# A change to a kernel

A Trainium2 kernel in raw Bass. Each change is traced through the code before it is run; then its result is given, and at the end why.

## The inputs

From the reference program:

~~~python
D_MODEL = 1024
BATCH = 1
SEQ = 256
DEPTH = 2
D_FF = 2816
CONV_K = 4
SSM_EXPAND = 2
SSM_INNER = SSM_EXPAND * D_MODEL
SSM_HEAD_DIM = 64
SSM_HEADS = SSM_INNER // SSM_HEAD_DIM
SSM_GROUPS = 4
SSM_STATE = 128
SSM_CONV_DIM = SSM_INNER + 2 * SSM_GROUPS * SSM_STATE
SSM_CHUNK = 128
DN_HEADS = 8
DN_HEAD_K = 128
DN_HEAD_V = 128
DN_K_DIM = DN_HEADS * DN_HEAD_K
DN_V_DIM = DN_HEADS * DN_HEAD_V
DN_CONV_DIM = 2 * DN_K_DIM + DN_V_DIM
DN_CHUNK = 64
IN_SPLIT_SIZES = (SSM_INNER, SSM_CONV_DIM, SSM_HEADS,
                  DN_CONV_DIM, DN_V_DIM, DN_HEADS, DN_HEADS,
                  D_MODEL, D_MODEL)
IN_DIM = sum(IN_SPLIT_SIZES)
EPS = 1e-6
HEAD_DIM = 64
N_HEADS_MOBA = 6
N_HEADS_MLA = 4
N_HEADS_FOX = 6
MOBA_BLOCK = 256
MOBA_TOPK = 3
MOBA_Q_BLOCK = 32
Q_BLOCK = 128
MLA_Q_RANK = 256
MLA_KV_RANK = 128
MLA_NOPE_DIM = 64
MLA_ROPE_DIM = 32
MLA_V_DIM = 64
MLA_QK_DIM = MLA_NOPE_DIM + MLA_ROPE_DIM
ROPE_THETA = 10000.0
T5_BUCKETS = 32
T5_MAX_DIST = 1024
def setup_inputs(seed=0):
    out = dict(first_inputs(seed))
    for name, value in second_inputs(seed + 1).items():
        if name != "x":
            out[name + "_2"] = value
    return out
def setup_inputs(seed=0):
    import zlib
    import numpy as np
    out = dict(_drawn_inputs(seed))
    spreads = {}
    factors = {'dn_norm': 4.252, 'ffn2_norm': 3.655, 'conv_b_2': 4.938, 'ssm_norm': 3.075}
    for name, (base, spread) in spreads.items():
        noise = np.random.default_rng([zlib.crc32(name.encode()), seed]).standard_normal(out[name].shape)
        drawn = base * np.exp(spread * noise) if base else spread * noise
        out[name] = __import__('jax').numpy.asarray(drawn.astype(out[name].dtype))
    for name, factor in factors.items():
        out[name] = (out[name] * factor).astype(out[name].dtype)
    return out
~~~

## The kernel

This version passes the check below. Parts that the changes do not touch are left out, as marked.

~~~python
from contextlib import ExitStack
from dataclasses import dataclass
import numpy as np
import concourse.bass as bass
from concourse import mybir
F32 = mybir.dt.float32
F32R = mybir.dt.float32r
ALU = mybir.AluOpType
FN = mybir.ActivationFunctionType
AX_X = mybir.AxisListType.X
P = 128
S = 256
# ... lines 13 to 19 left out
SI, SG, SH, SP, SN = 2048, 4, 32, 64, 128
HG = SH // SG
SCONV = SI + 2 * SG * SN
DH, DK = 8, 128
# ... lines 24 to 33 left out
AH, MH, XH_, HD = 6, 4, 6, 64
QR, KVR, ROPE = 256, 128, 32
QKD = 96
# ... lines 37 to 50 left out
PAR2, NPAR2 = table([("mix_pre", ND), ("mix_post", ND), ("ffn_pre", ND), ("ffn_post", ND), ("b_f", 1),
                     ("q_norm", QR // P), ("kv_norm", 1), ("cw", KC2 * 2 * NF), ("cb", 2 * NF)])
# ... lines 53 to 63 left out
        self.sem = k.ctx.enter_context(k.nc.semaphore(name))
        self.place = {step: i + 1 for i, step in enumerate(steps)}
        self.told = 0
    def on(self, rnd, step):
        return rnd * len(self.place) + self.place[step]
    def one(self, rnd, step):
        self.told += 1
        assert self.told == self.on(rnd, step), (self.sem, rnd, step, self.told)
        return 1
# ... lines 73 to 108 left out
def wide(mask, n, width=P):
    return mask.unsqueeze(1).to_broadcast([P, n, width])
# ... lines 111 to 117 left out
DELTA_PE = ("turned", "kk", "qk", "ut", "mp1", "mt1", "mu1", "mp2", "mt2", "mu2", "mp3", "mt3",
# ... lines 119 to 125 left out
class Memory:
    def __init__(self, nc):
        self.nc, self.at = nc, 2048
    def put(self, name, shape, dt=F32, past=0):
        n = 4
        for s in shape[1:]:
            n *= s
        unit = 1024 if n >= 1024 else 64
        self.at = -(-(self.at - past) // unit) * unit + past
        t = self.nc.alloc_sbuf_tensor_at(name, shape, dt, offset=self.at)
        self.at += -(-n // 32) * 32
        assert self.at <= 228160, (name, self.at)
        return t
class Kernel:
    def __init__(self, nc, ctx, io):
        self.nc, self.ctx, self.io, self.layer = nc, ctx, io, 0
        self.psum = ctx.enter_context(nc.psum_tensor("psum", [P, 8, 512], F32))
        sem = lambda name: ctx.enter_context(nc.semaphore(name))
# ... lines 144 to 154 left out
        self.rows_act, self.rows_dve = line("rows_act", ("eg", "dec")), line("rows_dve", ("gaps", "clamped"))
        self.bias_line_out, self.bias_in, self.stored = sem("bias_line_out"), sem("bias_in"), sem("out_stored")
        self.io_pe = line("turned_pe", ("x0", "x1", "x2", "x3", "out0", "out1"))
        self.io_dve = line("turned_dve", ("h0", "h1", "h2", "h3", "out0", "out1"))
        self.norm_act, self.norm_dve = line("norm_act", NORM_ACT), line("norm_dve", NORM_DVE)
        self.norm_pe = line("norm_pe", ("summed",))
        self.added = line("added", ("b0", "b1", "b2", "b3"))
        self.ffn_act, self.ffn_dve = line("ffn_act", ("gate", "hi")), line("ffn_dve", ("gs", "us", "mult", "lo"))
        self.conv_act, self.silu_act = line("conv_act", ("tap0", "tap1")), line("silu_act", ("out",))
        self.conv_dve = line("conv_dve", ("pad", "a0", "b0", "a1", "b1", "a2", "b2"))
        self.cgate_act, self.cup_act = line("cgate_act", ("tap0", "tap1")), line("cup_act", ("tap0", "tap1"))
        self.cgate_dve = line("cgate_dve", ("pad", "a0", "b0", "a1", "b1"))
# ... lines 167 to 180 stand in the diff
                                            "both2", "lo2", "d3", "both3", "lo3"))
        self.merge_act = line("merge_act", ("hi0", "hi1", "hi2", "hi3"))
        self.bias_pe, self.bias_dve = line("bias_pe", ("line", "flip")), line("bias_dve", ("copy", "neg"))
        self.bias_act = line("bias_act", ("t5",))
        self.qn_act, self.qn_dve = line("qn_act", ("sq", "ln", "rs", "hi")), line("qn_dve", ("scaled", "lo"))
        self.kn_act, self.kn_dve = line("kn_act", ("sq", "ln", "rs", "hi")), line("kn_dve", ("scaled", "lo"))
        self.lat_pe = line("latent_pe", ("q_sum", "kv_sum", "rot", "va", "vf"))
        self.lat_act = line("latent_act", ("abs", "exp", "ln", "km", "vm", "qm"))
        self.lat_dve = line("latent_dve", ("fg", "f", "logf", "scan", "cum", "neg", "rq", "qcos", "ksin", "kcos",
                                           "qrot", "krot", "va", "vf"))
        self.att = [tuple(line(f"attend{side}_{e}", steps) for e, steps in (
            ("pe", ("scores", "turned", "out")), ("act", ("p0", "p1", "p2", "p3", "pt")),
# ... lines 193 to 195 left out
        self.fin_act, self.fin_dve = line("final_act", ("sq0", "sq1", "sq2", "sq3")), line(
            "final_dve", ("h0", "h1", "h2", "h3"))
# ... lines 198 to 205 left out
    def bank(self, i):
        return self.psum[:, i, :]
# ... lines 208 to 211 left out
    def rs(self, n=2):
        return self.scale[:, 0, :].unsqueeze(1).to_broadcast([P, n, S])
def layout(k):
    m = Memory(k.nc)
    k.h, k.tmp = m.put("h", [P, ND, S]), m.put("tmp", [P, ND, S])
    k.xh, k.xl = m.put("x_hi", [P, ND, S], F32R, 192), m.put("x_lo", [P, ND, S], F32R, 192)
    k.scale, k.ones = m.put("rs", [P, 2, S]), m.put("ones", [P, P])
    k.eps, k.con0, k.one_row = m.put("eps", [P, 2]), m.put("con0", [P, NCON0]), m.put("one_row", [XH_, S])
    k.pv, k.pv2 = m.put("pv", [P, L, NPAR1]), m.put("pv2", [P, L, NPAR2])
    k.gb, k.ub = m.put("gate", [P, 2, 2 * S]), m.put("up", [P, 2, 2 * S])
    k.raw = [m.put(f"raw{i}", [P, BLK]) for i in range(RING)]
    k.hi = [m.put(f"w_hi{i}", [P, BLK], F32R) for i in range(RING)]
    k.lo = [m.put(f"w_lo{i}", [P, BLK], F32R) for i in range(RING)]
    k.con1 = m.put("con1", [P, NCON1])
    k.act, k.up = k.gb[:, 0, :], k.ub[:, 0, :]
    base = m.at
    k.hid_h, k.hid_l = m.put("hid_hi", [P, NF, S], F32R, 192), m.put("hid_lo", [P, NF, S], F32R, 192)
# ... lines 229 to 235 stand in the diff
    k.qk = m.put("qk_scales", [P, 2 * DH, S], F32, 224)
    at = m.at = max(m.at, after_yd)
    k.qkv = m.put("qkv", [P, 3 * DH, S], F32, 192)
    work = m.at
    k.xbc = k.qkv
    m.at = at
    k.ys_h = m.put("ys_hi", [P, SI // P, S], F32R, 192)
    m.at = work
    k.zd = m.put("zd", [P, DH, S])
    k.dn = {n: m.put("dn_" + n, [P, c]) for n, c in (("un", 1024), ("qd", 1024), ("kbg", 1024), ("kdec", 1024),
                                                    ("vb", 1024), ("kk", 512), ("aqk", 512), ("km", 512),
                                                    ("eg", DH * S), ("dec", DH * P), ("beta", DH * P))}
    last = m.at
    m.at = work
    k.sm = {n: m.put("ssm_" + n, [P, c]) for n, c in (("w", 2048), ("cs", 1024), ("cb", 512), ("bt", 2 * P),
                                                      ("xd", 1024), ("xe", 512))}
    k.sm["state"] = k.act
    k.spread = [m.put(f"ssm_spread{i}", [P, HG * S]) for i in range(2)]
    k.gates = m.put("gates", [P, 2 * ND, S])
    last = m.at = max(m.at, last)
    k.hs, k.hd = m.put("heads_ssm", [SH, 5, S]), m.put("heads_dn", [DH, 6, S])
    m.at = last
    k.z = m.put("z", [P, SI // P, S], F32, 192)
    m.at = last
    k.ys_l = m.put("ys_lo", [P, SI // P, S], F32R, 192)
    m.at = work
    k.mg_h, k.mg_l = m.put("merged_hi", [P, ND, S], F32R, 160), m.put("merged_lo", [P, ND, S], F32R, 160)
    m.at = late
    k.con2, k.t5 = m.put("con2", [P, NCON2]), m.put("t5_bias", [P, AH, S + P])
    after = m.at
    k.cont, k.relb = m.put("con_t5", [P, NCONT]), m.put("rel_bias", [32, AH])
    k.line_, k.slid = m.put("bias_line", [AH, S + P]), m.put("bias_slid", [P, AH, S])
    m.at = base
    k.qm, k.km, k.kr = m.put("q_mla", [P, MH, S]), m.put("k_mla", [P, MH, S]), m.put("k_rope", [P, 2, S])
    k.va, k.vf, k.vm = m.put("v_moba", [P, 2, 3 * P]), m.put("v_fox", [P, 2, 3 * P]), m.put("v_mla", [P, 2, S])
    k.abuf = [[m.put(f"{n}{i}", shape) for n, shape in (("scores", [P, 2, S + P]), ("probs_t", [P, 2, S + P]),
                                                       ("softmax", [P, 3, 4]))] for i in range(2)]
    k.dec = m.put("decay", [XH_, 4, S])
    k.lat_h, k.lat_l = m.put("latent_hi", [P, 3, S], F32R), m.put("latent_lo", [P, 3, S], F32R)
    assert m.at <= late
    m.at = after
    k.pa, k.pf = m.put("proj_a", [P, 12, S]), m.put("proj_f", [P, 9, S])
    m.at = after
    k.pads, k.y = m.put("pads2", [P, 4, 2 + S]), m.put("sums", [P, ND, S])
    m.at = max(m.at, after + 21 * S * 4)
    k.oin_h, k.oin_l = m.put("heads_hi", [P, ND, S], F32R, 192), m.put("heads_lo", [P, ND, S], F32R, 192)
    k.att_out = k.tmp
def chunk_parts(w, l, row, n, col, cols=None):
    w = w[l:l + 1]
    if cols is None:
# ... lines 286 to 289 left out
    return [((lambda r, a=a: r[:, :].rearrange("p (c n) -> p c n", c=4)[:, :, a * P:a * P + P]),
             whole[:, :, cols[a]:cols[a] + P].rearrange("o (c p) n -> p (o c) n", p=P)) for a in range(2)]
# ... lines 292 to 295 left out
class Plan:
    def __init__(self, k):
        self.k, self.rounds = k, {}
    def unit(self, w, l, col, nk, src, kind, arg, line, step, cols=None):
# ... lines 300 to 305 left out
        for c in range(0, nk, 4):
            n = min(4, nk - c)
            out.append(Block(chunk_parts(w, l, c * P, n, col, cols), n * 256, u, (*src, c, n), c == 0, c + n == nk))
# ... lines 309 to 328 left out
def weight_plan(k, io):
    p = Plan(k)
    x, hid, ys, yd, mg = (k.xh, k.xl), (k.hid_h, k.hid_l), (k.ys_h, k.ys_l), (k.yd_h, k.yd_l), (k.mg_h, k.mg_l)
    def adds(name, w, l, nk, src, nxt, scale):
        p.run(name, [p.unit(w, l, 256 * n, nk, src, "add", (n, nxt, scale), k.added, f"b{n}") for n in range(4)])
# ... lines 334 to 351 left out
    for l in range(L):
        ffn("ffn1", l, ("mix_norm", l))
        w = io["w_in"]
        p.run(f"mix_a{l}", [p.unit(w, l, None, ND, x, "small", (l,), k.small_dve, "raw", (COL_DT, COL_B))]
# ... lines 356 to 424 left out
def act_split(k, w):
    nc, b = k.nc, w.split
    w.split += 1
    if b < len(k.blocks):
# ... lines 429 to 432 left out
        nc.scalar.copy(k.hi[b % RING][:, 0:n], k.raw[b % RING][:, 0:n]).then_inc(k.hi_made, 1)
def lo_split(k, w, eng, by):
    b = w.split
    w.split += 1
    if b < len(k.blocks) and k.lo_by[b] == by:
        n = k.blocks[b].width
        eng.wait_ge(k.hi_made, b + 1)
        eng.tensor_tensor(k.lo[b % RING][:, 0:n], k.raw[b % RING][:, 0:n], k.hi[b % RING][:, 0:n].bitcast(F32),
                          ALU.subtract).then_inc(k.lo_made[by], 1)
# ... lines 442 to 497 left out
def act_stream(k, w, name, side=None):
# ... lines 499 to 504 left out
def dve_stream(k, w, name, side=None):
# ... lines 506 to 577 left out
    bank = k.bank(u.bank)
# ... lines 579 to 614 left out
        ins = nc.scalar.activation(k.xh[:, c, :], k.h[:, c, :], FN.Copy, scale=gain(c))
# ... lines 616 to 621 left out
        ins = nc.vector.scalar_tensor_tensor(k.xl[:, c, :], k.h[:, c, :], gain(c), k.xh[:, c, :].bitcast(F32),
                                             ALU.mult, ALU.subtract)
# ... lines 624 to 644 left out
def act_rsqrt(k, a, n, out, sums, width):
    nc = k.nc
    nc.scalar.activation(out, sums, FN.Ln, scale=1.0 / width, bias=k.eps[:, 0:1]).then_inc(a.sem, a.one(n, "ln"))
    nc.scalar.wait_ge(a.sem, a.on(n, "ln"))
    nc.scalar.activation(out, out, FN.Exp, scale=-0.5).then_inc(a.sem, a.one(n, "rs"))
# ... lines 650 to 663 left out
def act_add(k, w, u):
    p, nxt, scale = u.arg
# ... lines 666 to 672 left out
def dve_add(k, w, u):
    nc, (p, nxt, scale), n = k.nc, u.arg, u.rnd
    hb = flat(k.h[:, two(p), :])
    nc.vector.wait_ge(k.mm_done, u.done)
    nc.vector.scalar_tensor_tensor(hb, k.bank(u.bank), scale, hb, ALU.mult, ALU.add).then_inc(
# ... lines 678 to 692 left out
def act_hidden(k, u):
    nc, a, d, n = k.nc, k.ffn_act, k.ffn_dve, u.rnd
    i = u.arg[1]
    nc.scalar.wait_ge(d.sem, d.on(n, "mult"))
    nc.scalar.copy(flat(k.hid_h[:, two(i), :]), k.ub[:, n % 2, :]).then_inc(a.sem, a.one(n, "hi"))
# ... lines 698 to 708 left out
def dve_hidden(k, u):
# ... lines 710 to 715 left out
    nc.vector.tensor_tensor(up, up, g, ALU.mult).then_inc(d.sem, d.one(n, "mult"))
    yield
    nc.vector.wait_ge(a.sem, a.on(n, "hi"))
    nc.vector.tensor_tensor(flat(k.hid_l[:, two(i), :]), up, flat(k.hid_h[:, two(i), :]).bitcast(F32),
                            ALU.subtract).then_inc(d.sem, d.one(n, "lo"))
# ... lines 721 to 724 left out
def taps_act(k, a, n, d, taps, weight, bias, pad, acc):
    nc = k.nc
    nc.scalar.wait_ge(d.sem, d.on(n, "pad"))
    for j in range(2):
        nc.scalar.activation(acc[:, j, :], pad[:, j, taps - 1:taps - 1 + S], FN.Identity, scale=weight(j, taps - 1),
                             bias=bias(j) if bias else 0.0).then_inc(a.sem, a.one(n, f"tap{j}"))
def pad_dve(k, d, u, n, taps, pad, before):
# ... lines 732 to 735 left out
    nc.vector.tensor_tensor(pad[:, :, taps - 1:taps - 1 + S], pair(k.bank(u.bank)), k.rs(), ALU.mult).then_inc(
        d.sem, d.one(n, "pad"))
# ... lines 738 to 753 left out
def act_conv(k, w, u):
    nc, n, (c, dst), l = k.nc, u.rnd, u.arg, k.layer
    weight = lambda j, t: k.pv[:, l, PAR1[u.kind][0] + 4 * (c + j) + t:PAR1[u.kind][0] + 4 * (c + j) + t + 1]
    bias = lambda j: k.pv[:, l, PAR1["ssm_cb"][0] + c + j:PAR1["ssm_cb"][0] + c + j + 1]
# ... lines 758 to 768 left out
def dve_conv(k, w, u):
# ... lines 770 to 775 left out
    pad_dve(k, k.conv_dve, u, n, 4, k.pad, 1)
    yield
    taps_dve(k, k.conv_act, k.conv_dve, n, 4, weight, k.pad, pair(k.bank(u.bank)))
# ... lines 779 to 816 left out
def small_views(k):
    raw = flat(k.tmp[0:SH, :, :])
    dt, la, ac, te, sc = (k.hs[:, i, :] for i in range(5))
    beta, g, eg, bg, ed, scd = (k.hd[:, i, :] for i in range(6))
    return (raw[:, 0:2 * S], raw[0:DH, 2 * S:3 * S], raw[0:DH, S:2 * S], dt, la, ac, te, sc, beta, g, eg, bg, ed, scd)
def act_softplus(k, n, x, scratch, line, step, names):
# ... lines 823 to 826 left out
    nc.scalar.activation(scratch, scratch, FN.Exp, scale=-1.0).then_inc(a.sem, a.one(n, names[1]))
    nc.scalar.wait_ge(a.sem, a.on(n, names[1]))
    nc.scalar.activation(scratch, scratch, FN.Ln, bias=1.0).then_inc(a.sem, a.one(n, names[2]))
def act_small(k, n):
    nc, a, d = k.nc, k.small_act, k.small_dve
    raw, raw_a, raw_b, dt, la, ac, te, sc, beta, g, eg, bg, ed, scd = small_views(k)
# ... lines 833 to 836 left out
    nc.scalar.activation(k.nega[0:SH, 0:1], par1(k, "ssm_alog", rows=SH), FN.Exp).then_inc(a.sem, a.one(n, "nega"))
    nc.scalar.activation(k.nega[0:DH, 1:2], par1(k, "dn_alog", rows=DH), FN.Exp).then_inc(a.sem, a.one(n, "negd"))
    yield
    nc.scalar.wait_ge(d.sem, d.on(n, "ac"))
    for t in range(2):
        ins = nc.scalar.activation(te[:, tile(t)], ac[:, tile(t)], FN.Exp, scale=-1.0,
                                   bias=ac[:, t * P + P - 1:t * P + P])
# ... lines 844 to 850 left out
    for c in range(S // DC):
        s = slice(c * DC, c * DC + DC)
        nc.scalar.activation(ed[:, s], g[:, s], FN.Exp, scale=-1.0, bias=g[:, c * DC + DC - 1:c * DC + DC])
    nc.scalar.activation(eg, g, FN.Exp).then_inc(a.sem, a.one(n, "eg"))
# ... lines 855 to 860 left out
def dve_small(k, u):
    nc, a, d, n = k.nc, k.small_act, k.small_dve, u.rnd
    raw, raw_a, raw_b, dt, la, ac, te, sc, beta, g, eg, bg, ed, scd = small_views(k)
    nc.vector.wait_ge(k.mm_done, u.done)
    nc.vector.tensor_tensor(raw_a, k.bank(7)[0:DH, 0:S], k.scale[0:DH, 0, :], ALU.mult).then_inc(
        d.sem, d.one(n, "raw_a"))
    nc.vector.tensor_tensor(pair(raw), pair(k.bank(u.bank)[0:SH, :]),
                            k.scale[0:SH, 0, :].unsqueeze(1).to_broadcast([SH, 2, S]), ALU.mult).then_inc(
# ... lines 869 to 871 left out
    nc.vector.tensor_scalar(dt, raw[:, 0:S], par1(k, "ssm_dtb", rows=SH), None, ALU.add).then_inc(
# ... lines 873 to 878 left out
    nc.vector.tensor_scalar(la, dt, k.nega[0:SH, 0:1], -1.0, ALU.mult, ALU.mult).then_inc(d.sem, d.one(n, "la"))
    nc.vector.wait_ge(d.sem, d.on(n, "la"))
    for t in range(2):
        ins = nc.vector.tensor_tensor_scan(ac[:, tile(t)], k.ones[0:SH, :], la[:, tile(t)], 0.0, ALU.mult, ALU.add)
    ins.then_inc(d.sem, d.one(n, "ac"))
# ... lines 884 to 889 left out
    nc.vector.tensor_scalar(scd, g, k.nega[0:DH, 1:2], -1.0, ALU.mult, ALU.mult).then_inc(d.sem, d.one(n, "scd"))
    nc.vector.wait_ge(d.sem, d.on(n, "scd"))
    for c in range(S // DC):
        s = slice(c * DC, c * DC + DC)
        ins = nc.vector.tensor_tensor_scan(g[:, s], k.ones[0:DH, 0:DC], scd[:, s], 0.0, ALU.mult, ALU.add)
    ins.then_inc(d.sem, d.one(n, "gc"))
    yield
    nc.vector.wait_ge(a.sem, a.on(n, "eg"))
    nc.vector.tensor_tensor(bg, beta, eg, ALU.mult).then_inc(d.sem, d.one(n, "bg"))
    for _ in range(10):
# ... lines 900 to 905 stand in the diff
    raw, raw_a, raw_b, dt, la, ac, te, sc, beta, g, eg, bg, ed, scd = small_views(k)
    for _ in range(16):
        yield
    nc.tensor.wait_ge(k.small_dve.sem, k.small_dve.on(n, "bg"))
    out = k.bank(6)
    for i, a in enumerate((dt, ac, te)):
        for t in range(2):
            nc.tensor.transpose(out[:, (2 * i + t) * SH:(2 * i + t + 1) * SH], a[:, tile(t)], k.ident(SH))
    for i, a in enumerate((g, beta, bg, ed)):
        for t in range(2):
            at = 6 * SH + (2 * i + t) * DH
            ins = nc.tensor.transpose(out[:, at:at + DH], a[:, tile(t)], k.ident(DH))
    ins.then_inc(k.small_pe.sem, k.small_pe.one(n, "turned"))
    yield
def scol(k, what, t, h, n=1):
    at = (2 * ("dt", "ac", "te").index(what) + t) * SH + h
    return k.cols[:, at:at + n]
def dcol(k, what, t, h, n=1):
    at = 6 * SH + (2 * ("g", "beta", "bg", "ed").index(what) + t) * DH + h
    return k.cols[:, at:at + n]
# ... lines 926 to 933 left out
        ins = nc.tensor.matmul(k.bank(4 + 2 * (p % 2) + which), k.ones[:, :], flat(qk_scratch(k, which, p)), start=True,
                               stop=True)
    ins.then_inc(k.qk_pe.sem, k.qk_pe.one(4 * l + p, "out"))
def act_qk_ln(k, l, p):
    nc = k.nc
    nc.scalar.wait_ge(k.qk_pe.sem, k.qk_pe.on(4 * l + p, "out"))
    for which in range(2):
        ins = nc.scalar.activation(flat(qk_scratch(k, which, p)), k.bank(4 + 2 * (p % 2) + which), FN.Ln, scale=1.0,
                                   bias=k.eps[:, 0:1])
    ins.then_inc(k.qk_ln.sem, k.qk_ln.one(4 * l + p, "out"))
def act_qk_exp(k, l, p):
    nc = k.nc
    nc.scalar.wait_ge(k.qk_ln.sem, k.qk_ln.on(4 * l + p, "out"))
    for which in range(2):
        a = flat(qk_scratch(k, which, p))
        ins = nc.scalar.activation(a, a, FN.Exp, scale=-0.5, bias=0.0 if which else k.eps[:, 1:2])
# ... lines 950 to 955 left out
        ins = nc.vector.tensor_tensor(a, a, qk_scratch(k, which, p), ALU.mult)
# ... lines 957 to 979 left out
class Pair:
    def __init__(self, k, h0, side):
# ... lines 982 to 984 left out
        self.eg, self.sdec, self.sbeta = (part(n, h0 // 2, DH // 2) for n in ("eg", "dec", "beta"))
        self.state = k.act[:, side * S:side * S + S]
# ... lines 987 to 990 left out
        self.bank = lambda i: k.bank(4 + 2 * side + i)
        self.a, self.b = (self.bank(i)[:, 0:4 * DC] for i in range(2))
        self.q, self.k, self.v = (lambda h, n=n: k.qkv[:, n * DH + h0 + h, :] for n in range(3))
        self.two = lambda n: k.qkv[:, n * DH + h0:n * DH + h0 + 2, :]
        self.o = k.qkv[:, h0:h0 + 2, :]
# ... lines 996 to 1001 left out
def cs(h, c):
# ... lines 1003 to 1005 left out
def pe_delta(k, r, h0, side):
    nc, (pe, act, dve, pool), d = k.nc, k.delta[side], Pair(k, h0, side)
# ... lines 1008 to 1013 left out
    nc.tensor.wait_ge(k.qk_dve.sem, k.qk_dve.on(4 * (r // 2) + h0 // 2, "out"))
# ... lines 1015 to 1022 left out
    ins.then_inc(pe.sem, pe.one(r, "turned"))
# ... lines 1024 to 1058 left out
        ins = nc.tensor.matmul(d.bank(0)[half(a), tile(i)], d.U[half(a), square(i)], d.vb[half(a), tile(i)], start=True,
                               stop=True, skip_group_check=True)
# ... lines 1061 to 1093 left out
        ins = nc.tensor.matmul(d.bank(1)[:, n * S:n * S + S], k.ones[:, :], d.work[:, n, :], start=True, stop=True,
                               skip_group_check=True)
# ... lines 1096 to 1100 left out
def act_rows(k, l):
    nc, a = k.nc, k.rows_act
    nc.scalar.wait_ge(k.gates_in, 80 * (l + 1))
    nc.scalar.activation(k.dn["eg"][:, :], k.dn["eg"][:, :], FN.Exp).then_inc(a.sem, a.one(l, "eg"))
    nc.scalar.wait_ge(k.rows_dve.sem, k.rows_dve.on(l, "clamped"))
    nc.scalar.activation(k.dn["dec"][:, :], k.dn["dec"][:, :], FN.Exp).then_inc(a.sem, a.one(l, "dec"))
def dve_rows(k, l):
    nc, d, dec = k.nc, k.rows_dve, k.dn["dec"]
    by = dcol(k, "g", 0, 0, 2 * DH).rearrange("p (t h) -> p h t", t=2)
    nc.vector.wait_ge(k.gates_in, 80 * (l + 1))
    nc.vector.wait_ge(k.small_dve.sem, k.small_dve.on(l, "cols"))
    view = dec[:, :].rearrange("p (h t j) -> p h t j", h=DH, t=2)
    nc.vector.tensor_tensor(view, view, by.unsqueeze(3).to_broadcast([P, DH, 2, DC]), ALU.subtract).then_inc(
        d.sem, d.one(l, "gaps"))
    nc.vector.wait_ge(d.sem, d.on(l, "gaps"))
    nc.vector.tensor_scalar(dec[:, :], dec[:, :], 0.0, None, ALU.min).then_inc(d.sem, d.one(l, "clamped"))
def act_delta(k, r, h0, side):
# ... lines 1118 to 1121 left out
    nc.scalar.copy(d.T, d.b).then_inc(act.sem, act.one(r, "t"))
    yield
    for level in range(1, LEVELS):
# ... lines 1125 to 1127 left out
        nc.scalar.copy(d.M, d.a).then_inc(act.sem, act.one(r, f"m{level}"))
# ... lines 1129 to 1131 left out
    for a, src, step in ((1, d.a, "wt1"), (0, d.b, "wt")):
        nc.scalar.copy(four(d.wt)[:, :, half(a)], four(src)).then_inc(act.sem, act.one(r, step))
# ... lines 1134 to 1147 left out
    nc.scalar.activation(d.high, d.bank(1), FN.Ln, scale=1.0 / DK, bias=k.eps[:, 0:1]).then_inc(
# ... lines 1149 to 1151 left out
    nc.scalar.activation(d.high, d.high, FN.Exp, scale=-0.5).then_inc(act.sem, act.one(r, "oex"))
# ... lines 1153 to 1155 left out
    nc.scalar.copy(k.yd_h[:, h0:h0 + 2, :], d.work[:, 2:4, :]).then_inc(act.sem, act.one(r, "hi"))
def dve_delta(k, r, h0, side):
# ... lines 1158 to 1161 left out
    nc.vector.wait_ge(k.qk_dve.sem, k.qk_dve.on(4 * (r // 2) + h0 // 2, "out"))
    nc.vector.tensor_tensor(d.qd, flat(d.two(0)), d.eg, ALU.mult).then_inc(dve.sem, dve.one(r, "qd"))
    nc.vector.wait_ge(pe.sem, pe.on(r, "turned"))
    for out, scale, src in ((d.kbg, "bg", 0), (d.kdec, "ed", 0), (d.vb, "beta", 1)):
        by = dcol(k, scale, 0, 0, 2 * DH).rearrange("p (t h) -> p h t", t=2)[:, h0:h0 + 2, :]
        ins = nc.vector.tensor_tensor(grid(out), grid(d.bank(src)),
                                      by.unsqueeze(3).to_broadcast([P, 2, 2, P]), ALU.mult)
# ... lines 1169 to 1172 left out
    nc.vector.wait_ge(k.rows_act.sem, k.rows_act.on(r // 2, "dec"))
# ... lines 1174 to 1183 left out
    nc.vector.tensor_tensor(four(d.U), wide(con1(k, "eye", 0, DC), 4, DC), four(d.U), ALU.subtract).then_inc(
# ... lines 1185 to 1188 left out
    for level in range(1, LEVELS):
        yield
        if level < LEVELS - 1:
            nc.vector.wait_ge(pe.sem, pe.on(r, f"mt{level}"))
            nc.vector.tensor_tensor(d.T, d.T, d.a, ALU.subtract).then_inc(dve.sem, dve.one(r, f"mt{level}"))
        nc.vector.wait_ge(pe.sem, pe.on(r, f"mu{level}"))
        nc.vector.tensor_tensor(d.U, d.U, d.b, ALU.subtract).then_inc(dve.sem, dve.one(r, f"mu{level}"))
# ... lines 1196 to 1200 left out
    for c in range(S // DC):
        t, rows = c // 2, chunk_rows(c)
        if c:
            nc.vector.wait_ge(pe.sem, pe.on(r, f"ws{c}"))
            un_c = d.un[rows, :].rearrange("p (h t v) -> p h t v", h=2, t=2)[:, :, t, :]
            nc.vector.tensor_tensor(un_c, un_c, d.ws_p[rows, :].rearrange("p (h v) -> p h v", h=2),
                                    ALU.subtract).then_inc(dve.sem, dve.one(r, f"new{c}"))
# ... lines 1208 to 1226 left out
    nc.vector.tensor_tensor(d.high, d.high, flat(k.zd[:, h0:h0 + 2, :]), ALU.mult).then_inc(
# ... lines 1228 to 1230 left out
    nc.vector.tensor_tensor(k.yd_l[:, h0:h0 + 2, :], d.work[:, 2:4, :], k.yd_h[:, h0:h0 + 2, :].bitcast(F32),
                            ALU.subtract).then_inc(dve.sem, dve.one(r, "lo"))
def pool_delta(k, r, h0, side):
    nc, (pe, act, dve, pool), d = k.nc, k.delta[side], Pair(k, h0, side)
# ... lines 1235 to 1257 left out
        for one in list(sides):
# ... lines 1259 to 1264 left out
class Heads:
    def __init__(self, k, g, side):
        n = HG // 2
        self.h0, self.c0 = g * HG + side * n, 4 * g + 2 * side
        part = lambda a: a[:, side * a.shape[1] // 2:(side + 1) * a.shape[1] // 2]
        self.w, self.cs, self.cb, self.bt = part(k.sm["w"]), part(k.sm["cs"]), part(k.sm["cb"]), part(k.sm["bt"])
        self.xd, self.xe, self.state = part(k.sm["xd"]), part(k.sm["xe"]), part(k.sm["state"])
        self.bank = lambda i: k.bank(4 + 2 * side + i)
        nx = SI // P
        self.B, self.C = k.xbc[:, nx + g, :], k.xbc[:, nx + SG + g, :]
        self.cb_p, self.xt_p, self.y_p = self.bank(0), self.bank(1), self.bank(1)
        self.ac, self.ac_in = part(k.spread[g % 2]), k.rows_in[g % 2]
        self.y = k.tmp[:, 2 * side:2 * side + 2, :]
HN = HG // 2
def per_head(a):
    return a.rearrange("p (h s) -> p h s", h=HN)
def pe_ssm(k, r, g, side):
    nc, (pe, act, dve, pool), b = k.nc, k.ssm[side], Heads(k, g, side)
    if g == 0:
        nc.tensor.wait_ge(k.silu_act.sem, k.silu_act.on((r // SG + 1) * NCONV // 2 - 1, "out"))
    if r:
        nc.tensor.wait_ge(dve.sem, dve.on(r - 1, "skip"))
# ... lines 1287 to 1291 left out
    nc.tensor.transpose(b.cb_p[:, tile(2)], b.B[:, 0:P], k.ident()).then_inc(pe.sem, pe.one(r, "cb"))
# ... lines 1293 to 1296 left out
    ins.then_inc(pe.sem, pe.one(r, "turned"))
    yield
    yield
    nc.tensor.wait_ge(dve.sem, dve.on(r, "xe"))
    nc.tensor.wait_ge(act.sem, act.on(r, "ea"))
    nc.tensor.matmul(b.bank(0)[:, 0:S], b.bt, b.xe, start=True, stop=True).then_inc(pe.sem, pe.one(r, "state"))
    yield
    nc.tensor.wait_ge(dve.sem, dve.on(r, "w"))
    nc.tensor.wait_ge(pool.sem, pool.on(r, "cs"))
    nc.tensor.wait_ge(act.sem, act.on(r, "state"))
    for c in range(HN // 2):
        part = lambda i, t: b.y_p[i * SP:i * SP + SP, c * S + t * P:c * S + t * P + P]
        for t in range(2):
            for i in range(2):
                h = 2 * c + i
                nc.tensor.matmul(part(i, t), b.xd[:, t * S + h * SP:t * S + h * SP + SP],
                                 b.w[:, h * S + t * P:h * S + t * P + P], start=True, stop=(t == 0),
                                 skip_group_check=True)
        for i in range(2):
            h = 2 * c + i
            ins = nc.tensor.matmul(part(i, 1), b.state[:, h * SP:h * SP + SP], b.cs[:, h * P:h * P + P], start=False,
# ... lines 1318 to 1323 left out
def act_rows_out(k, l):
    nc, out = k.nc, k.io["delta_rows"][l]
    nc.scalar.dma_start(k.io["rows"][l * SH:l * SH + SH, :], k.hs[:, 2, :]).then_inc(k.rows_out, 16)
# ... lines 1327 to 1331 left out
def act_delta_rows_in(k, l):
    nc, src = k.nc, k.io["delta_rows"][l]
    over = lambda row, rows: row.unsqueeze(0).to_broadcast([rows, row.shape[0]])
    nc.scalar.wait_ge(k.gates_out, 80 * (l + 1))
    nc.scalar.dma_start(k.dn["eg"][:, :], over(src[0], P)).then_inc(k.gates_in, 16)
    for i, name in ((1, "dec"), (2, "beta")):
        for a in range(2):
            nc.scalar.dma_start(k.dn[name][half(a), :], over(src[i, a * DH * P:(a + 1) * DH * P], DC)).then_inc(
                k.gates_in, 16)
def act_rows_in(k, l, g):
    first = l * SH + g * HG
    k.nc.scalar.wait_ge(k.rows_out, 16 * (l + 1))
    k.nc.scalar.dma_start(k.spread[g % 2][:, :].rearrange("p (h s) -> p h s", h=HG),
                          k.io["rows"][first:first + HG, :].unsqueeze(0).to_broadcast([P, HG, S])).then_inc(
                              k.rows_in[g % 2], 16)
def act_ssm(k, r, g, side):
# ... lines 1348 to 1379 stand in the diff
        c = slice(t * S, t * S + S)
        ins = nc.vector.tensor_tensor(per_head(b.xd[:, c]), per_head(b.xt_p[:, c]), over(scol(k, "dt", t, b.h0, HN)),
                                      ALU.mult)
        if t == 0:
            continue
        ins.then_inc(dve.sem, dve.one(r, "xd"))
    nc.vector.tensor_copy(b.bt, b.cb_p[:, tile(2)]).then_inc(dve.sem, dve.one(r, "bt"))
    nc.vector.tensor_tensor(b.cb.rearrange("p (t l) -> p t l", t=2),
                            b.cb_p[:, 0:2 * P].rearrange("p (t l) -> p t l", t=2), wide(con1(k, "causal"), 2),
                            ALU.mult).then_inc(dve.sem, dve.one(r, "cb"))
    nc.vector.wait_ge(dve.sem, dve.on(r, "xd"))
    nc.vector.tensor_tensor(per_head(b.xe), per_head(b.xd[:, 0:S]), over(scol(k, "te", 0, b.h0, HN)),
                            ALU.mult).then_inc(dve.sem, dve.one(r, "xe"))
# ... lines 1393 to 1400 stand in the diff
    nc.vector.wait_ge(pe.sem, pe.on(r, "y"))
    if r:
        nc.vector.wait_ge(k.tail_dve.sem, k.tail_dve.on(r - 1, "scaled"))
    for c in range(2):
        ins = nc.vector.scalar_tensor_tensor(b.y[:, c, :], k.xbc[:, b.c0 + c, :], par1(k, "ssm_d", b.c0 + c),
                                             b.y_p[:, c * S:c * S + S], ALU.mult, ALU.add)
    ins.then_inc(dve.sem, dve.one(r, "skip"))
    nc.vector.wait_ge(dve.sem, dve.on(r, "skip"))
    if g == 0:
        nc.vector.wait_ge(k.unit_act.sem, k.unit_act.on(r // SG * NPLAIN + (SI + DH * DK) // 256 - 1, "out"))
    nc.vector.tensor_tensor(b.y, b.y, k.z[:, b.c0:b.c0 + 2, :], ALU.mult).then_inc(dve.sem, dve.one(r, "z"))
def pool_ssm(k, r, g, side):
    nc, (pe, act, dve, pool), b = k.nc, k.ssm[side], Heads(k, g, side)
    yield
    yield
    nc.gpsimd.wait_ge(act.sem, act.on(r, "ea"))
    nc.gpsimd.tensor_tensor(per_head(b.cs), per_head(b.cs), wide(b.C[:, P:S], HN), ALU.mult).then_inc(
        pool.sem, pool.one(r, "cs"))
    yield
def act_tail(k, r, g):
    nc, a, d = k.nc, k.tail_act, k.tail_dve
    y, work = k.tmp[:, 0:4, :], k.tmp[:, 4:8, :]
    for side in range(2):
        dve = k.ssm[side][2]
# ... lines 1425 to 1432 left out
    nc.scalar.activation(k.scale[:, 1, :], k.bank(6)[:, S:2 * S], FN.Ln, scale=1.0 / 512, bias=k.eps[:, 0:1]).then_inc(
        a.sem, a.one(r, "ln"))
    nc.scalar.wait_ge(a.sem, a.on(r, "ln"))
    nc.scalar.activation(k.scale[:, 1, :], k.scale[:, 1, :], FN.Exp, scale=-0.5).then_inc(a.sem, a.one(r, "rs"))
# ... lines 1437 to 1439 left out
    nc.scalar.copy(k.ys_h[:, 4 * g:4 * g + 4, :], work).then_inc(a.sem, a.one(r, "hi"))
def dve_tail(k, r, g):
# ... lines 1442 to 1446 left out
    for c in range(4):
        ins = nc.vector.scalar_tensor_tensor(work[:, c, :], y[:, c, :], par1(k, "ssm_norm", 4 * g + c), k.scale[:, 1, :],
# ... lines 1449 to 1452 left out
    nc.vector.tensor_tensor(k.ys_l[:, 4 * g:4 * g + 4, :], work, k.ys_h[:, 4 * g:4 * g + 4, :].bitcast(F32),
                            ALU.subtract).then_inc(d.sem, d.one(r, "lo"))
def pe_tail(k, r, g):
# ... lines 1456 to 1460 left out
    act = k.ssm[1][1]
    nc.tensor.wait_ge(act.sem, act.on(min(r + 1, SG * (r // SG) + SG - 1), "state"))
    for c in range(4):
        ins = nc.tensor.matmul(k.bank(6)[:, S:2 * S], k.ones[:, :], work[:, c, :], start=(c == 0), stop=(c == 3),
                               skip_group_check=True)
    ins.then_inc(k.tail_pe.sem, k.tail_pe.one(r, "sum"))
    yield
def ssm_groups(heads, tail, k, l):
    behind = None
    for g in range(SG):
# ... lines 1471 to 1488 left out
def dve_merge(k, u):
# ... lines 1490 to 1498 left out
    nc.vector.tensor_tensor(flat(k.mg_l[:, two(n), :]), t, flat(k.mg_h[:, two(n), :]).bitcast(F32),
                            ALU.subtract).then_inc(m.sem, m.one(r, f"lo{n}"))
    return
    yield
def act_merge(k, u):
    nc, m, a, (n,), r = k.nc, k.merge_dve, k.merge_act, u.arg, u.rnd
    nc.scalar.wait_ge(m.sem, m.on(r, f"both{n}"))
    nc.scalar.copy(k.mg_h[:, two(n), :], k.tmp[:, two(n), :]).then_inc(a.sem, a.one(r, f"hi{n}"))
    return
    yield
def pe_mixer1(k, w, l, n):
# ... lines 1510 to 1516 left out
    pe_stream(k, w, f"branch_s{l}", lambda c: (k.tail_dve, SG * l + c // 4, "lo"))
# ... lines 1518 to 1554 left out
def pe_layer1(k, w, l):
# ... lines 1556 to 1561 left out
    bias = pe_bias(k)
# ... lines 1563 to 1665 left out
        ins = nc.scalar.copy(k.t5[:, h, S:S + P], b[:, P:S])
# ... lines 1667 to 1683 left out
        ins = nc.tensor.matmul(k.bank(4 + h // 2)[:, (h % 2) * S:(h % 2) * S + S], flip, k.slid[:, h, :], start=True,
                               stop=True, skip_group_check=True)
    ins.then_inc(k.bias_pe.sem, k.bias_pe.one(0, "flip"))
    yield
def dve_bias(k):
# ... lines 1689 to 1692 left out
    nc.vector.tensor_copy(k.line_[:, :], k.bank(7)[0:AH, 0:S + P]).then_inc(d.sem, d.one(0, "copy"))
    nc.vector.wait_ge(d.sem, d.on(0, "copy"))
# ... lines 1695 to 1703 left out
def dve_rope(k, u):
    nc, bank = k.nc, k.bank(u.bank)
    nc.vector.wait_ge(k.mm_done, u.done)
    nc.vector.tensor_tensor(k.kr[64:96, 0, :], bank[64:96, 0:S], k.scale[64:96, 0, :], ALU.mult)
    nc.vector.tensor_tensor(k.pf[:, 8, :], bank[:, S:2 * S], k.scale[:, 0, :], ALU.mult).then_inc(
# ... lines 1709 to 1711 left out
def dve_forget(k, r, done):
    nc, d = k.nc, k.lat_dve
    nc.vector.wait_ge(k.mm_done, done)
    nc.vector.tensor_tensor(k.dec[:, 0, :], k.bank(7)[0:XH_, 0:S], k.scale[0:XH_, 0, :], ALU.mult).then_inc(
# ... lines 1716 to 1718 left out
def act_small_norm(k, r, src, chunks, a, d, total, dst):
# ... lines 1720 to 1725 left out
    nc.scalar.copy(k.lat_h[:, dst:dst + chunks, :], k.tmp[:, 0:chunks, :]).then_inc(a.sem, a.one(r, "hi"))
    yield
def dve_small_norm(k, r, src, chunks, gain, a, d, dst):
# ... lines 1729 to 1731 left out
        ins = nc.vector.scalar_tensor_tensor(k.tmp[:, c, :], src[:, c, :], gain(c), k.scale[:, 1, :], ALU.mult,
                                             ALU.mult)
# ... lines 1734 to 1736 left out
    nc.vector.tensor_tensor(k.lat_l[:, dst:dst + chunks, :], k.tmp[:, 0:chunks, :],
                            k.lat_h[:, dst:dst + chunks, :].bitcast(F32), ALU.subtract).then_inc(d.sem, d.one(r, "lo"))
    yield
def act_aside(k, r):
# ... lines 1741 to 1751 left out
    nc.scalar.activation(sc, sc, FN.Exp, scale=-1.0).then_inc(a.sem, a.one(r, "exp"))
    nc.scalar.wait_ge(a.sem, a.on(r, "exp"))
    nc.scalar.activation(sc, sc, FN.Ln, bias=1.0).then_inc(a.sem, a.one(r, "ln"))
    yield
def dve_aside(k, r):
# ... lines 1757 to 1765 left out
    nc.vector.scalar_tensor_tensor(f, f, 0.0, sc, ALU.min, ALU.subtract).then_inc(d.sem, d.one(r, "logf"))
# ... lines 1767 to 1777 left out
        ins = nc.tensor.matmul(k.bank(7)[:, 0:S], k.ones[:, :], k.tmp[:, j, :], start=(j == 0), stop=(j == 1))
# ... lines 1779 to 1787 left out
def pe_mixer2(k, w, l, n):
# ... lines 1789 to 1793 left out
        ins = three(nc, k.bank(7)[0:XH_, 0:S], hi[:, at], lo[:, at], k.xh[:, kc, :], k.xl[:, kc, :], kc == 0,
                    kc == ND - 1)
# ... lines 1796 to 1825 left out
    def turned(step, src, banks):
# ... lines 1827 to 1850 left out
def act_mixer2(k, w, l):
# ... lines 1852 to 1863 left out
    nc.scalar.copy(k.km[0:HD, :, :], k_p[0:HD, :].rearrange("p (h s) -> p h s", h=MH)).then_inc(a.sem, a.one(r, "km"))
    nc.scalar.copy(flat(k.vm[:, :, :]), v_p).then_inc(a.sem, a.one(r, "vm"))
    nc.scalar.copy(k.qm[0:QKD, :, :], q_p[0:QKD, :].rearrange("p (h s) -> p h s", h=MH)).then_inc(
        a.sem, a.one(r, "qm"))
    act_stream(k, w, f"att_g{l}")
    def heads_in(p):
        for side in range(2):
            dve = k.att[side][2]
            nc.scalar.wait_ge(dve.sem, dve.on(4 * l + p, "out"))
        nc.scalar.copy(k.oin_h[:, two(p), :], k.att_out[:, two(p), :]).then_inc(
# ... lines 1874 to 1882 left out
def dve_mixer2(k, w, l):
# ... lines 1884 to 1899 left out
    def heads_in(p):
        nc.vector.wait_ge(k.oin_act.sem, k.oin_act.on(r, f"hi{p}"))
        nc.vector.tensor_tensor(k.oin_l[:, two(p), :], k.att_out[:, two(p), :], k.oin_h[:, two(p), :].bitcast(F32),
                                ALU.subtract).then_inc(k.oin_dve.sem, k.oin_dve.one(r, f"lo{p}"))
# ... lines 1904 to 1916 left out
        ins = nc.vector.tensor_copy(dst[:, t, :], k.bank(banks[t])[:, 0:3 * P])
# ... lines 1918 to 1937 left out
        ins = nc.vector.tensor_tensor(k.km[rr, h, :], k.kr[rr, 0, :], k.kr[rr, 1, :], ALU.add)
# ... lines 1939 to 1962 left out
def pe_attend(k, r, n, side):
# ... lines 1964 to 1966 left out
    bank = lambda i: k.bank(4 + 2 * side + i)
# ... lines 1968 to 1991 left out
    ins.then_inc(pe.sem, pe.one(r, "turned"))
# ... lines 1993 to 2002 left out
def act_attend(k, r, n, side):
    nc, (pe, act, dve), (s, pt, red) = k.nc, k.att[side], k.abuf[side]
    bank = lambda i: k.bank(4 + 2 * side + i)
# ... lines 2006 to 2014 left out
    nc.scalar.wait_ge(pe.sem, pe.on(r, "turned"))
    for h in range(2):
        ins = nc.scalar.copy(pt[:, h, :], bank(h)[:, 0:S + P])
    ins.then_inc(act.sem, act.one(r, "pt"))
    yield
def dve_attend(k, r, n, side):
    nc, (pe, act, dve), (s, pt, red) = k.nc, k.att[side], k.abuf[side]
    kind, c = PAIRS[2 * n + side]
    bank = lambda i: k.bank(4 + 2 * side + i)
    scale = float(QKD if kind == "mla" else HD) ** -0.5
    yield
    nc.vector.wait_ge(pe.sem, pe.on(r, "scores"))
    for h in range(2):
        bias = k.t5[:, 2 * c + h, :] if kind == "moba" else con2(k, "mask")
        nc.vector.scalar_tensor_tensor(s[:, h, :], bank(h)[:, 0:S + P], scale, bias, ALU.mult, ALU.add).then_inc(
# ... lines 2030 to 2041 left out
        ins = nc.vector.tensor_scalar(s[:, h, o:o + keys], s[:, h, o:o + keys], red[:, 2, a:a + 1], None, ALU.mult)
# ... lines 2043 to 2103 left out
        nc.scalar.wait_ge(k.up_dve.sem, k.up_dve.on(n - 2, "mult"))
    nc.scalar.activation(k.gb[:, n % 2, :], acc, FN.Gelu_apprx_tanh).then_inc(k.up_act.sem, k.up_act.one(n, "gelu"))
def act_conv_up(k, u):
# ... lines 2107 to 2113 left out
    nc.scalar.wait_ge(k.up_dve.sem, k.up_dve.on(n, "mult"))
    nc.scalar.copy(flat(k.hid_h[:, two(i), :]), k.ub[:, n % 2, :]).then_inc(k.up_act.sem, k.up_act.one(n, "hi"))
# ... lines 2116 to 2122 left out
def dve_conv_up(k, u):
# ... lines 2124 to 2134 left out
    nc.vector.tensor_tensor(out, acc, k.gb[:, n % 2, :], ALU.mult).then_inc(d.sem, d.one(n, "mult"))
# ... lines 2136 to 2138 left out
    nc.vector.tensor_tensor(flat(k.hid_l[:, two(i), :]), out, flat(k.hid_h[:, two(i), :]).bitcast(F32),
                            ALU.subtract).then_inc(d.sem, d.one(n, "lo"))
# ... lines 2141 to 2334 left out
~~~

## The check

Each version is built for the chip and then run in the instruction-level simulator with its race detector on. The run must end, and the outputs must be finite and agree with the reference within bounds. A version can fail by a data race, a semaphore race, a deadlock, NaN or inf, wrong values, a read of memory that it has not written, or a refusal by the build. The simulator fills memory that was never written with NaN and refuses most reads of bytes that still belong to an earlier tile.

## Change 1, to the kernel above

~~~diff
--- before.py
+++ after.py
@@ -167,14 +167,14 @@
         self.cup_dve = line("cup_dve", ("pad", "a0", "b0", "a1", "b1"))
         self.small_act = line("small_act", ("abs", "exp", "ln", "nega", "negd", "te", "beta", "abs2", "exp2", "ln2", "eg"))
         self.small_dve = line("small_dve", ("raw_a", "raw", "dt", "sp", "la", "ac", "g", "sp2", "scd", "gc", "bg",
-                                            "cols"))
+                                            "cols", "minus"))
         self.small_pe = line("small_pe", ("turned",))
         self.unit_act, self.unit_dve = line("unit_act", ("out",)), line("unit_dve", ("out",))
         self.delta = [tuple(line(f"delta{side}_{e}", steps) for e, steps in (
             ("pe", DELTA_PE), ("act", DELTA_ACT), ("dve", DELTA_DVE), ("pool", DELTA_POOL))) for side in range(2)]
         self.ssm = [tuple(line(f"ssm{side}_{e}", steps) for e, steps in (
             ("pe", ("cb", "turned", "state", "y")), ("act", ("ea", "dec", "state")),
-            ("dve", ("clamped", "xd", "bt", "cb", "xe", "w", "skip", "z")), ("pool", ("cs",)))) for side in range(2)]
+            ("dve", ("xd", "bt", "cb", "xe", "w", "skip", "z")), ("pool", ("cs",)))) for side in range(2)]
         self.tail_act, self.tail_pe = line("tail_act", ("sq", "ln", "rs", "hi")), line("tail_pe", ("sum",))
         self.tail_dve = line("tail_dve", ("scaled", "lo"))
         self.merge_dve = line("merge_dve", ("s0", "s1", "s2", "s3", "d0", "both0", "lo0", "d1", "both1", "lo1", "d2",
@@ -229,7 +229,8 @@
     late = m.at
     m.at = base
     k.nega = m.put("nega", [P, 2])
-    k.cols, k.pad = m.put("cols", [P, 6 * SH + 8 * DH]), m.put("pad", [P, 2, 3 + S])
+    k.cols, k.minus = m.put("cols", [P, 6 * SH + 8 * DH]), m.put("minus_ac", [P, 2 * SH])
+    k.pad = m.put("pad", [P, 2, 3 + S])
     yd = m.at
     k.yd_h, k.yd_l = m.put("yd_hi", [P, DH, S], F32R, 224), m.put("yd_lo", [P, DH, S], F32R, 224)
     after_yd, m.at = m.at, yd
@@ -900,6 +901,9 @@
         yield
     nc.vector.wait_ge(k.small_pe.sem, k.small_pe.on(n, "turned"))
     nc.vector.tensor_copy(k.cols[:, :], k.bank(6)[:, 0:6 * SH + 8 * DH]).then_inc(d.sem, d.one(n, "cols"))
+    nc.vector.wait_ge(d.sem, d.on(n, "cols"))
+    nc.vector.tensor_scalar(k.minus[:, :], scol(k, "ac", 0, 0, 2 * SH), -1.0, None, ALU.mult).then_inc(
+        d.sem, d.one(n, "minus"))
     yield
 def pe_small(k, n):
     nc = k.nc
@@ -1348,32 +1352,29 @@
     nc, (pe, act, dve, pool), b = k.nc, k.ssm[side], Heads(k, g, side)
     yield
     nc.scalar.wait_ge(b.ac_in, 16 * (r // 2 + 1))
+    if g == 0:
+        nc.scalar.wait_ge(k.small_dve.sem, k.small_dve.on(r // SG, "minus"))
     if r:
         nc.scalar.wait_ge(pe.sem, pe.on(r - 1, "y"))
     nc.scalar.activation(per_head(b.cs), per_head(b.ac)[:, :, P:S], FN.Exp).then_inc(act.sem, act.one(r, "ea"))
-    nc.scalar.wait_ge(dve.sem, dve.on(r, "clamped"))
-    nc.scalar.activation(b.w, b.w, FN.Exp).then_inc(act.sem, act.one(r, "dec"))
-    if side == 1 and g + 2 < SG:
-        for pe, act, dve, pool in k.ssm:
-            nc.scalar.wait_ge(act.sem, act.on(r, "ea"))
-            nc.scalar.wait_ge(dve.sem, dve.on(r, "clamped"))
-        act_rows_in(k, r // SG, g + 2)
-    yield
-    nc.scalar.wait_ge(pe.sem, pe.on(r, "state"))
-    nc.scalar.copy(b.state, b.bank(0)[:, 0:S]).then_inc(act.sem, act.one(r, "state"))
-    yield
-    yield
-    yield
-def dve_ssm(k, r, g, side):
-    nc, (pe, act, dve, pool), b = k.nc, k.ssm[side], Heads(k, g, side)
-    yield
-    nc.vector.wait_ge(b.ac_in, 16 * (r // 2 + 1))
     for h in range(HN):
         for t in range(2):
             o = slice(h * S + t * P, h * S + t * P + P)
-            ins = nc.vector.tensor_scalar(b.w[:, o], b.ac[:, o], scol(k, "ac", t, b.h0 + h), 0.0, ALU.subtract,
-                                          ALU.min)
-    ins.then_inc(dve.sem, dve.one(r, "clamped"))
+            ins = nc.scalar.activation(b.w[:, o], b.ac[:, o], FN.Exp, bias=k.minus[:, t * SH + b.h0 + h:t * SH + b.h0 + h + 1])
+    ins.then_inc(act.sem, act.one(r, "dec"))
+    if side == 1 and g + 2 < SG:
+        for pe, act, dve, pool in k.ssm:
+            nc.scalar.wait_ge(act.sem, act.on(r, "dec"))
+        act_rows_in(k, r // SG, g + 2)
+    yield
+    nc.scalar.wait_ge(pe.sem, pe.on(r, "state"))
+    nc.scalar.copy(b.state, b.bank(0)[:, 0:S]).then_inc(act.sem, act.one(r, "state"))
+    yield
+    yield
+    yield
+def dve_ssm(k, r, g, side):
+    nc, (pe, act, dve, pool), b = k.nc, k.ssm[side], Heads(k, g, side)
+    yield
     nc.vector.wait_ge(pe.sem, pe.on(r, "turned"))
     over = lambda a: a.unsqueeze(2).to_broadcast([P, HN, SP])
     for t in range(2):
@@ -1393,8 +1394,8 @@
     yield
     nc.vector.wait_ge(act.sem, act.on(r, "dec"))
     nc.vector.wait_ge(dve.sem, dve.on(r, "cb"))
-    nc.vector.tensor_tensor(per_head(b.w), per_head(b.w), b.cb.unsqueeze(1).to_broadcast([P, HN, S]),
-                            ALU.mult).then_inc(dve.sem, dve.one(r, "w"))
+    nc.vector.scalar_tensor_tensor(per_head(b.w), per_head(b.w), 1.0, b.cb.unsqueeze(1).to_broadcast([P, HN, S]),
+                                   ALU.min, ALU.mult).then_inc(dve.sem, dve.one(r, "w"))
     yield
     yield
     yield
~~~

### Trace

1. The diff, hunk by hunk.
 - `small_dve` gains a thirteenth step `"minus"`. Each `ssm` DVE line loses `"clamped"`, going from 8 steps to 7.
 - `layout`: a new `k.minus`, `[P, 2 * SH]` F32, sits between `k.cols` and `k.pad`.
 - `dve_small`: after `"cols"`, a wait and a `tensor_scalar` write `-ac` into `k.minus`.
 - `act_ssm`: a wait for `"minus"` at `g == 0`. The clamped wait and the single Exp over `b.w` are replaced by 8 Exp activations from `b.ac` with bias `k.minus`. The refill guard waits for `"dec"` on both sides.
 - `dve_ssm`: the `ac_in` wait and the 8 subtract/min instructions go.
 - `dve_ssm`: the `w` product becomes `min(w, 1.0) * cb` in one `scalar_tensor_tensor`.

2. Step counts. `on` uses `len(self.place)`, so 13 and 7 apply to every wait. In `dve_small` the increments come in the order cols (12), minus (13), matching `told`. For `ssm` DVE the increments xd 1, bt 2, cb 3, xe 4, w 5, skip 6, z 7 follow the code order. ACT keeps ea 1, dec 2, state 3. No printed line still names `"clamped"` for `ssm`; the one in `rows_dve` is a separate line. The `one` assertions hold in what is printed.

3. Space. `cols` is 256 floats, 1024 B, at some X aligned to 1024. `minus` is 256 B at X+1024. `pad` is 2*259*4 = 2072 B, aligned to 1024, so it moves from X+1024 to X+2048 and its rounded end from X+3104 to X+4128. `yd_h` starts at X+4320 instead of X+3296, and everything above shifts by exactly 1024 B. `qkv` is at X+21696, `work` at X+46272, `last` at X+101376 after `gates`, and `z` ends at X+117952. X depends on `RING`, `NCON0` and `NCON1`, whose lines are left out, so no total can be formed. Growth is 1 KiB against the 228160 limit; no printed line shows an overflow.

4. Who writes `k.minus` before its first read? `scol(k, "ac", 0, 0, 2 * SH)` is columns 2*32 = 64 to 127 of `cols`, which `tensor_copy(k.cols[:, :], ...)` writes in full. The wait on `"cols"` covers the same-engine read-after-write that the VectorE DRAIN does not. ACT reads column `t * SH + b.h0 + h`. For g=0 side 0, h=0, t=0: column 0. For g=1 side 1, h=2, t=1: h0 = 12, column 32+14 = 46. Last, g=3 side 1, h=3, t=1: h0 = 28, column 63. `scol("ac", t, h)` sits at (2+t)*32+h, so subtracting 64 gives the same index. The sign and head are right.

5. Is the read ordered for later groups? ACT waits at g=0 of each layer for `small_dve.on(r // SG, "minus")`, with r = 4l+g. For l=1, r=4, that is round 1, count 26. Groups 1 to 3 follow on the same queue after a wait already met. The overwrite in layer 1 comes after DVE has passed `wait_ge(act.sem, act.on(r, "dec"))` for every layer 0 round, and that count covers ACT's reads.

6. Does removing DVE's `ac_in` wait expose anything? DVE no longer reads `b.ac`; its first remaining action waits for `pe.on(r, "turned")`. It then writes `b.xd`, which PE read for y of r-1. PE's turned of round r comes after y of r-1 in program order, and matmuls complete in order. That closes it.

7. `b.w` write by ACT in round r: PE read it until y of r-1, and ACT waits `pe.on(r - 1, "y")`. DVE's w write of r-1 precedes that y, because PE waits for `"w"`. For r=0 the spread and w bytes come after earlier users, as before; ACT was already writing `b.cs` from the same pool there at that point, though the earlier guards are in left-out lines. The old first write of `b.w` in layer 1 was by DVE; the y wait covers the users of round r-1, and the users of these bytes between the two layers' SSM rounds are likely guarded in left-out lines.

8. Refill of `spread[g % 2]`. For g=0, side 1, ACT waits for `"dec"` on both sides at r, then issues the DMA for g=2 into spread 0. ea is count 1 and dec count 2 of the same ordered line, so dec covers both reads. DVE has no read left to guard. Could ACT wait on a side 0 increment it has not issued? Side 0's ea wait stood in the old code in the same segment, and dec is issued in that segment too, so side 0's dec precedes side 1's wait. For g=2 no refill is issued. `ac_in` at r=2 waits 16*(1+1) = 32 on rows_in[0], unchanged.

9. Deadlock from the new `"minus"` wait? DVE's minus needs only `"cols"`, which needs PE's `turned`, fed by `bg`. None of that depends on ACT's SSM work. There is no cycle.

10. Operands. An ACTIVATE bias may be a `[128,1]` SBUF operand, read with fp32 data. The `scalar_tensor_tensor` has an immediate scalar, the 3-D in0 `[P,4,256]` and the broadcast in1, a form close to others in the kernel. `b.w` in place is element for element. Both are legal. The `"cb"` and `"dec"` waits stand before it.

11. Values. Before: `min(ac_l - ac_s, 0)`, then Exp, so never above 1. Now: `Exp(ac_l - ac_s)` first, min with 1 afterwards. In the causal half ac_l ≤ ac_s, since `la = dt * exp(alog) * -1` is negative, so the result agrees. In the other half the exponent is positive. `ac` is a scan over P = 128 positions, so for l=0, s=127 the exponent is the sum of 127 values of dt*exp(alog). fp32 Exp leaves its range at about 88.7, that is, at an average dt*A of about 0.70.

12. Is 0.70 reached in some of 32 heads in two layers? dt is a softplus with bias `ssm_dtb`, and A is `exp(ssm_alog)`. Their draws are not printed. With A spread up to around 16, dt of only 0.044 suffices; with A near 1, dt near softplus(0) = 0.69 is borderline. Over 64 heads an overflow looks likely, not proved. Exp's far positive range gives +inf, written into `b.w` by ACT.

13. Does inf reach an output? `min(inf, 1.0)` is 1, and cb there is 0 from the causal mask, so the product is 0. Output values stay right. The non-finite value is in an intermediate written by an instruction, which counts as inf on the way if the run checks it. The te and cs exponentials stay ≤ 1.

14. Weighing. Ordering, indices, counts and operands close. The riskiest access is ACT's first read of `k.minus`, closed by the `"minus"` wait at g=0. The remaining exposure is the unclamped Exp in ACT: data-dependent but likely to overflow in some head in the first SSM round or soon after. If it does not overflow, or if intermediates are not checked, the version passes. The forecast leans to inf on the way.

Verdict before the run: it produces NaN or inf (chance of passing: 42 in 100).

### Result

The version produced NaN or inf.

~~~text
NonfiniteError: dt.float32@ssm_spread0_104_set+1536:[[2048, 128], [1, 128]]_acted has 121 nonfinite elements, 0.738525390625%
~~~

## Trying a fix

Steps 12 and 13 found this fault. Offset 1536 in `ssm_spread0` is head 6, so side 1, `h` = 2, `t` = 0; 121 of 128 × 128 results is 0.7385%. The exponent must be bounded before `FN.Exp`; ACT can do it, keeping VectorE relieved and `k.minus` in use.

~~~diff
--- before.py
+++ after.py
@@ -174,5 +174,5 @@
             ("pe", DELTA_PE), ("act", DELTA_ACT), ("dve", DELTA_DVE), ("pool", DELTA_POOL))) for side in range(2)]
         self.ssm = [tuple(line(f"ssm{side}_{e}", steps) for e, steps in (
-            ("pe", ("cb", "turned", "state", "y")), ("act", ("ea", "dec", "state")),
+            ("pe", ("cb", "turned", "state", "y")), ("act", ("ea", "gap", "dec", "state")),
             ("dve", ("xd", "bt", "cb", "xe", "w", "skip", "z")), ("pool", ("cs",)))) for side in range(2)]
         self.tail_act, self.tail_pe = line("tail_act", ("sq", "ln", "rs", "hi")), line("tail_pe", ("sum",))
@@ -1361,6 +1361,8 @@
         for t in range(2):
             o = slice(h * S + t * P, h * S + t * P + P)
-            ins = nc.scalar.activation(b.w[:, o], b.ac[:, o], FN.Exp, bias=k.minus[:, t * SH + b.h0 + h:t * SH + b.h0 + h + 1])
-    ins.then_inc(act.sem, act.one(r, "dec"))
+            ins = nc.scalar.activation(b.w[:, o], b.ac[:, o], FN.Abs, bias=k.minus[:, t * SH + b.h0 + h:t * SH + b.h0 + h + 1])
+    ins.then_inc(act.sem, act.one(r, "gap"))
+    nc.scalar.wait_ge(act.sem, act.on(r, "gap"))
+    nc.scalar.activation(b.w, b.w, FN.Exp, scale=-1.0).then_inc(act.sem, act.one(r, "dec"))
     if side == 1 and g + 2 < SG:
         for pe, act, dve, pool in k.ssm:
~~~

`Exp(-|ac_l - ac_s|)` never exceeds 1. In the causal half `ac_l <= ac_s`, so it equals the wanted decay; elsewhere the mask multiplies a finite value by 0. The new `"gap"` step takes the ACT count to 4 per round, and its wait orders the in-place read. `"dec"` still follows every read of `b.ac`. What remains is the name `FN.Abs`, likely used in left-out lines, and a race hidden by the early stop. Chance of passing: 88 in 100.

The patched version passed the check.

The passing run confirms that the bounded exponent clears the check and that `FN.Abs`, which the try guessed from left-out lines, is accepted. The patched version was not run on a chip. The patch cures the fault and keeps the work on ACT. It gives up the single ACT step: the eight `FN.Exp` become `FN.Abs`, and one wait and one `FN.Exp` over `b.w` follow them. `ALU.min` with 1.0 is now redundant.

## Why change 1 failed

The deciding rule comes from the message: a non-finite activation result fails the run, even where later lines hide it. Before the change these lines were protected by `ALU.subtract` and then `ALU.min` with 0.0 on VectorE, ahead of `FN.Exp`.

On a chip (not run) +inf or a huge value meets `ALU.min` with 1.0 and becomes 1, then multiplies a masked zero of `b.cb`. Outputs should stay right, so only the checker objects, provided the unprinted `causal` mask holds zeros there.

The trace in hindsight. The forecast was right. Steps 11 and 13 decided it. Recounted, 88.7 / 127 is 0.70, and columns 0, 46 and 63, count 26 and the byte offsets up to X+117952 hold.

Step 3 has one false phrase, "everything above shifts by exactly 1024 B": `late` is set from `hid_h` and `hid_l` before `cols`, so `con2` and what is placed from `late` shift by 0.

Step 12 was a guess on unprinted draws; the result settles that the overflow occurs. It also settles step 13's doubt whether intermediates are checked. Steps 3 and 7 lean on left-out lines; the patched version passed with the same layout and the same wait for `y`.

To carry over. When a clamp moves from before an exponential to after it, make sure that the exponent stays below overflow for every element computed, masked ones included, because this check rejects a non-finite activation result even if a later min and mask discard it.
